# Convolution, differential attention and product-key experts for 512 tokens

A Trainium2 kernel in raw Bass, and a series of changes to it. Each change is traced through the code, then its result is given.

Weights stream in by DMA, Act rounds them to a high part, Pool or Vector forms the low part, and PE adds three products in PSUM, ordered by `raw_in`, `hi_done`, `lo_done` and `blk_done`. Vector picks 16 experts for each of 8 heads from product keys; the first 352 tokens spread their gates into `eg_flat`, while the others gather their expert rows. `gather_u` fills a ring of four `urows` slots, which Vector reduces against `x1e` and `x1t`, with `rows_in` and `rows_used` ordering the slots. Between dots Vector adds up gates that name the same expert (`sum_gates`), and after certain rows Pool writes them out (`put_gates`), held back by `sum_ok`. The dense value groups then use those gates, and `gather_v` fetches the value rows of the other tokens.

## The inputs

The reference program's inputs, by name, type and shape:

~~~text
x: float32 [1, 512, 2048]
p: float32 [1, 1, 512, 256]
w_in: float32 [1, 2048, 9216]
b_gate: float32 [1, 4096]
conv_dw_w: float32 [1, 31, 1, 1024]
conv_dw_b: float32 [1, 1024]
conv_ln_g: float32 [1, 1024]
conv_ln_b: float32 [1, 1024]
conv_w_out: float32 [1, 1024, 2048]
attn_lambda_q1: float32 [1, 64]
attn_lambda_k1: float32 [1, 64]
attn_lambda_q2: float32 [1, 64]
attn_lambda_k2: float32 [1, 64]
attn_subln_g: float32 [1, 128]
attn_w_o: float32 [1, 1024, 2048]
w_out: float32 [1, 2048, 2048]
ln1_g: float32 [1, 2048]
ln1_b: float32 [1, 2048]
peer_w_q: float32 [1, 2048, 2048]
peer_sub_keys: float32 [1, 8, 2, 128, 128]
peer_u: float32 [1, 16384, 2048]
peer_v: float32 [1, 16384, 2048]
ln2_g: float32 [1, 2048]
ln2_b: float32 [1, 2048]
ple_w_proj: float32 [1, 256, 2048]
ple_w_gate: float32 [1, 2048, 2048]
ple_b_gate: float32 [1, 2048]
~~~

## The kernel

This version passes the check below. Parts that the changes do not touch are left out, as marked.

~~~python
from contextlib import ExitStack
import concourse.bass as bass
from concourse import mybir
P = 128
F32 = mybir.dt.float32
F32R = mybir.dt.float32r
U32 = mybir.dt.uint32
ALU = mybir.AluOpType
ACT = mybir.ActivationFunctionType
AX = mybir.AxisListType
D = 2048
T = 512
TT = T // P
KD = D // P
CH = 1024
NH = 8
W = 31
NK = 128
TOPK = 16
PH = 8
ALPHA = 2.0 ** 0.25
LAM0 = 0.2
EPS = 1e-5
# ... lines 24 to 41 left out
NB = B8 + 2 * U8
NU = NB // 2
AHEAD = 4
FIRST_GATE_TAIL = 3 * NH
TD = T - P
NX = 32
TU = TD - NX
NJ = P // NX
NP = PH * TOPK
NRT = 6
PRE = 8
SOFT = 3
POST = PRE + 8 * NRT
RING = 4
NXP = NP // NJ
NUP = NXP + NP
N_TOP, N_REST = 4, 4
NCAND = N_TOP * TOPK + (TOPK - N_TOP) * N_REST
V_ROWS = [(0, 0, 0, 1, 2, 2, 2, 2), (1, 1, 1, 2, 1, 2, 1, 2), (1, 2, 1, 2, 1, 2, 1, 2), (1, 2, 1, 2, 1, 2, 1, 2),
          (1, 1, 1, 2, 1, 1, 1, 2), (1, 2, 1, 2, 1, 2, 1, 2), (1, 1, 1, 1, 0, 0, 0, 0)]
V_EARLY, V_LOOPED, V_EVE, V_LAST = 4, 4, 5, 6
V_PER = sum(V_ROWS[V_LOOPED])
V_START = [sum(sum(r) for r in V_ROWS[:n]) for n in range(V_EARLY + 1)]
V_START += [V_START[V_LOOPED] + 10 * V_PER]
V_START += [V_START[V_EVE] + sum(V_ROWS[V_EVE])]
assert V_START[V_LAST] + sum(V_ROWS[V_LAST]) == NUP
assert V_START[V_LOOPED] % 4 == 0 and 2 * V_PER % 4 == 0 and V_START[V_EARLY - 1] >= NXP
NTG = 24
TILE_DOTS = [j % 4 != 3 for j in range(32)]
POST_DOTS = [j % 5 != 4 and j < 20 for j in range(4 * (64 - POST))]
assert sum(TILE_DOTS) == NTG and NTG * NRT + sum(POST_DOTS) == NUP and NTG % RING == 0
assert NTG < NXP <= 2 * NTG
LAST = TD // P - 1
LANES = TU - LAST * P
MOVES = LANES // NX
NPL = NP * LANES // P
assert LANES % NX == 0 and NP - NPL == NX and LANES + NX == P
SUM_HEADS = [(a, h) for h in range(PH) for a in range(LAST + 1)]
SUM_ORDER = [(a, h * TOPK + k) for a, h in SUM_HEADS for k in range(TOPK)]
SUMS = len(SUM_ORDER) + NP - NPL
SUM_BLOCKS = 136
PUT_HEADS = [(a, h) for h in range(7) for a in (0, 1)] + [(2, 0), (0, 7), (2, 1), (1, 7)]
PUT_HEADS += [(2, h) for h in range(2, NPL // TOPK)]
PUT_ORDER = [(a, h * TOPK + k) for a, h in PUT_HEADS for k in range(TOPK)]
PUTS = len(PUT_ORDER)
PUT_SUM = [SUMS + 1 if a == LAST else SUM_ORDER.index((a, n)) + 1 for a, n in PUT_ORDER]
TILE_PUTS = [NP] * LAST + [NPL]
PUT_ROW = [6 + 150 * j // PUTS for j in range(PUTS)]
LEAD = 2
DVE_LO = B5 + 4 * PRE
C_BIAS, C_LNG, C_LNB, C_SLOPE, NCPAR = W, W + 1, W + 2, W + 3, W + 5
V_LN1G, V_LN1B, V_LN2G, V_LN2B, V_PLEB, V_BG, V_SUB = 0, 16, 32, 48, 64, 80, 112
NPV = 113
def build(nc, ws, xT, pT, cpar, pvec, lamT, keysT, u_tab, v_tab, out):
    out2 = out.rearrange("b t d -> (b t) d")
    gate_sp = nc.dram_tensor("gate_spill", (2 * KD, P, T), F32).ap()
    eg_all = nc.dram_tensor("expert_spill", (NK * P * 2 * TU + P * NX, 1), F32).ap()
    eg_sp = eg_all[0:NK * P * 2 * TU].rearrange("(k p c t) o -> k p c (t o)", k=NK, p=P, c=2)
    eg_flat = eg_all
    with ExitStack() as ctx:
        def sem(name):
            return ctx.enter_context(nc.semaphore(name))
        KB = 1024
        base = 16512
        size = 212832 - 64
        ctx.enter_context(nc.sbuf_tensor("arena", [P, size // 4], F32))
        def at(name, offset, shape, dt=F32):
            n = 4
            for s in shape[1:]:
                n *= s
            assert offset + n <= size, (name, offset + n, size)
            return nc.alloc_sbuf_tensor_at(name, shape, dt, offset=base + offset)
# ... lines 114 to 123 left out
        res = at("res", o_r, [P, KD, T])
        x1e = at("x1e", o_ahi, [P, KD, T])
        x1t = at("x1t", o_alo, [P, KD, T])
        urows = at("urows", o_s, [P, RING, D])
        vrows = at("vrows", o_alo, [P, RING, D])
# ... lines 129 to 137 left out
        def small(name, shape, dt=F32):
            n = 4
            for s in shape[1:]:
                n *= s
            t = at(name, c[0], shape, dt)
            c[0] += (n + 31) // 32 * 32
            return t
# ... lines 145 to 154 left out
        eps = small("eps", [P, 1])
        gcol = small("gcol", [P, TD // P])
        sel = small("sel", [P, NX])
        spare = small("spare", [P, NX])
# ... lines 159 to 212 left out
        c[0] = o_s
        top = small("top", [P, 2, TT, TOPK])
        topi = small("topi", [P, 2, TT, TOPK], U32)
        best = small("best", [P, TT, PH, TOPK])
        bnow = small("bnow", [P, TT, TOPK])
        pnow = small("pnow", [P, TT, TOPK], U32)
        gsum = small("gsum", [P, TT * PH])
        grcp = small("grcp", [P, TT * PH])
        assert c[0] <= o_s + 16 * KB
        c[0] = o_s + 16 * KB
        know = small("know", [P, 2, TT, PH, TOPK])
        bpos = small("bpos", [P, TT, PH, TOPK], U32)
        pick = small("pick", [P, 2, TT, PH, TOPK])
        gn = small("gn", [P, TT, PH, TOPK])
        pab = small("pab", [P, 4, 2 * NP], U32)
        assert c[0] <= o_c
        c[0] = o_after_ln
        pabf = small("pabf", [P, 4, 2 * NP])
        pij = small("pij", [P, 2, 2 * NP])
        term = small("term", [P, 2, 2 * NP])
        assert c[0] <= o_after_ln + 8 * KB
        c[0] = o_phase
        gd = small("gd", [P, NP])
        idf = small("idf", [P, NP])
        idx = small("idx", [P, NP], U32)
        hd = small("hd", [P, NP])
        xg = small("xg", [P, 2, NXP])
        hx = small("hx", [P, NXP])
        gates = small("gates", [P, 2, TD // P, NP])
        goff, gval = gates[:, 0].bitcast(U32), gates[:, 1]
        o_route = c[0]
        gflat = small("gflat", [P, TD // P, NP])
        gone = small("gone", [P, TD // P, NP])
        same = small("same", [P, 4, NP])
        twice = small("twice", [P, NX])
        aside = small("aside", [P, NX])
        xsrc = small("xsrc", [P, 2, NP])
        c[0] = o_route
        hg = small("hg", [P, 2, 2, 2, TU])
        wt = small("wt", [P, 2, TU])
        o_route_end = c[0]
        c[0] = max(c[0], o_after_ln + 8 * KB)
        hst = small("hst", [P, 2, TU])
        msum2 = at("msum2", o_after_ln, [P, T])
        sqo = [sqe, at("sqo1", o_xr, [P, 2, T]), at("sqo2", o_after_ln + 4 * KB, [P, 2, T])]
        sqsum = [at("sqsum0", o_mt, [P, T]), at("sqsum1", o_mt, [P, T]), at("sqsum2", o_after_ln + 2 * KB, [P, T])]
        o_p = c[0]
        c[0] = o_p
        assert c[0] <= size
        c[0] = o_after_ln
        sig = small("sig", [P, 2, T])
        yT = small("yT", [P, 2, T])
        phi = at("phi", c[0], [P, 2, T], F32R)
        yn = small("yn", [P, 2, TT, P])
        assert c[0] >= o_p
        pin = at("pin", c[0], [P, 2, T])
        plo = small("plo", [P, 2, T], F32R)
        assert c[0] <= size
        ps = [ctx.enter_context(nc.psum_tensor(f"bank{i}", [P, T], F32)) for i in range(4)]
        quad = ctx.enter_context(nc.psum_tensor("quad", [P, D], F32))
        ps += [quad[:, i * T:(i + 1) * T] for i in range(4)]
        ps_s, ps_t, ps_x, ps_o = ps[2:4], ps[4:6], ps[6], ps[7]
        raw_in = [sem(f"raw_in{i}") for i in range(4)]
        hi_done = sem("hi_done")
        lo_done = sem("lo_done")
# ... lines 278 to 319 left out
        sum_ok = sem("sum_ok")
        put = [sem(f"put{a}") for a in range(TD // P)]
        packed = sem("packed")
        evac5 = sem("evac5")
# ... lines 324 to 333 left out
        hx_gelu = sem("hx_gelu")
        rows_used = sem("rows_used")
        rows_in = [sem(f"rows_in{i}") for i in range(RING)]
        dots_ok = sem("dots_ok")
# ... lines 338 to 359 left out
        def _(sp):
            def load_unit(u, s):
                nxt = sp.snap(u + 2)
                for half in range(2):
                    sp.wait_ge(lo_done, 2 * u + (half + 1))
                    sp.dma_start(raw[:, s, half], ws[nxt, :, half]).then_inc(raw_in[2 * s + half], 16)
# ... lines 366 to 384 left out
            def load_gates(j, s):
                j = sp.snap(j)
                sp.dma_start(gl[:, s, 0], gate_sp[j]).then_inc(gl_in[s], 16)
                sp.dma_start(gl[:, s, 1], gate_sp[j + KD]).then_inc(gl_in[s], 16)
# ... lines 389 to 401 left out
            def load_x(j, s):
                j = sp.snap(j)
                sp.dma_start(xr[:, s], xT[:, j]).then_inc(xr_in[s], 16)
# ... lines 405 to 416 left out
            def expert_loads(first, n):
                with sp.Fori(0, n) as i:
                    for s in range(2):
                        load_unit(2 * i + first + (B4 // 2 + s), s)
            def load_hg(k, s):
                k2 = sp.snap(k * 2)
                sp.dma_start(hg[:, s], eg_sp[bass.ds(k2, 2)].rearrange("k p c t -> p k c t")
                             ).then_inc(hg_in[s], 16)
            expert_loads(0, U4 // 2 + POST)
# ... lines 426 to 429 left out
            def group_loads(g, first=False, hg_pairs=4):
                for k in range(8):
                    if first and k == 1:
                        for s in range(2):
                            sp.wait_ge(gelu_out[s], 16 * U5 // 2)
                    load_unit(g * 8 + (B6 // 2 + k), k % 2)
                    if k % 2 == 1 and k // 2 < hg_pairs:
                        sp.wait_ge(wt_ok, g * 8 + (8 + k + 1))
                        load_hg(sp.snap(g * 4 + (6 + k // 2)), k // 2 % 2)
# ... lines 439 to 450 left out
        def _(pool):
            nc.gpsimd.memset(ones[:], 1.0)
            nc.gpsimd.memset(eps[:], EPS)
            nc.gpsimd.memset(zero[:], 0.0)
            nc.gpsimd.iota(gcol[:], [[P, TD // P]], base=TU, channel_multiplier=1,
                           allow_small_or_imprecise_dtypes=True)
            nc.gpsimd.iota(spare[:], [[1, NX]], base=NK * P * 2 * TU, channel_multiplier=NX,
# ... lines 458 to 470 left out
            def lo_part(b, s):
                pool.wait_ge(hi_done, b + 1)
                nc.gpsimd.tensor_tensor(wlo[:, s], raw[:, s // 2, s % 2], whi[:, s].bitcast(F32),
                                        ALU.subtract).then_inc(lo_done, 1)
            def lo_parts(first, n):
                with pool.Fori(0, n // 4) as i:
                    for s in range(4):
                        lo_part(4 * i + (first + s), s)
            def sum_squares(i, n):
                for k in range(1, n, 2):
                    pool.wait_ge(ln[i]["sqr"], k + 1)
                    this = sqo[i][:, k // 2 % 2]
                    if k == 1:
                        ad = nc.gpsimd.tensor_copy(sqsum[i][:], this)
                    else:
                        pool.drain()
                        ad = nc.gpsimd.tensor_tensor(sqsum[i][:], sqsum[i][:], this, ALU.add)
                    ad.then_inc(ln[i]["sqr_sum"], 1)
            def spread_picks():
                pool.wait_ge(xsrc_ok, 1)
                for j in range(NJ):
                    pool.dma_start(xg[j * NX:(j + 1) * NX], xsrc[P - NX:P, :, j * NXP:(j + 1) * NXP]
                                   ).then_inc(xg_in, 16)
            def put_gate(a, n):
                if n == 0:
                    pool.wait_ge(zero_out, 16 * NK // 4)
                if n % TOPK == 0 and n:
                    pool.wait_ge(put[a], 16 * n)
                nc.gpsimd.indirect_dma_start(
                    eg_flat, bass.IndirectOffsetOnAxis(ap=goff[:, a, n:n + 1], axis=0),
                    gval[:, a, n:n + 1], None).then_inc(put[a], 16)
            def pack_last():
                for r in range(MOVES):
                    pool.dma_start(gates[LANES:P, :, LAST, r * NX:(r + 1) * NX],
                                   gates[r * NX:(r + 1) * NX, :, LAST, NPL:NP]).then_inc(packed, 16)
                pool.wait_ge(packed, 16 * MOVES)
            def put_gates(n):
                these = [j for j in range(PUTS) if PUT_ROW[j] == n]
                if these:
                    pool.wait_ge(sum_ok, max(PUT_SUM[j] for j in these))
                for j in these:
                    if PUT_ORDER[j] == (LAST, 0):
                        pack_last()
                    put_gate(*PUT_ORDER[j])
            def gather_u():
                for n in range(NUP):
                    if n >= RING:
                        pool.wait_ge(rows_used, n - RING + 1)
                    if n == RING // 2:
                        pool.wait_ge(offs_ok, 1)
                    at_col = xg[:, 0, n:n + 1].bitcast(U32) if n < NXP else idx[:, n - NXP:n - NXP + 1]
                    nc.gpsimd.indirect_dma_start(
                        urows[:, n % RING], None, u_tab,
                        bass.IndirectOffsetOnAxis(ap=at_col, axis=0)).then_inc(rows_in[n % RING], 16)
                    put_gates(n)
            def first_gates():
                for a in range(TD // P):
                    pool.wait_ge(put[a], 16 * TILE_PUTS[a])
                for s in range(2):
# ... lines 530 to 535 left out
            def gather_v():
                pool.wait_ge(blk_done, B6)
                for n in range(NUP):
                    if n >= RING:
                        pool.wait_ge(rows_used, NUP + n - RING + 1)
                    at_col = xg[:, 0, n:n + 1].bitcast(U32) if n < NXP else idx[:, n - NXP:n - NXP + 1]
                    nc.gpsimd.indirect_dma_start(
                        vrows[:, n % RING], None, v_tab,
                        bass.IndirectOffsetOnAxis(ap=at_col, axis=0)).then_inc(rows_in[n % RING], 16)
            lo_parts(0, B4 + AHEAD)
            sum_squares(1, KD)
# ... lines 547 to 557 left out
        def _(pe):
            def three(ps_out, hi, lo, xh, xl, first, last):
                pe.matmul(ps_out, hi, xh, start=first, stop=False)
                pe.matmul(ps_out, hi, xl, start=False, stop=False)
                return pe.matmul(ps_out, lo, xh, start=False, stop=last)
# ... lines 563 to 572 left out
            def norm_mean(i, total):
                pe.wait_ge(ln[i]["sum"], 1)
                pe.matmul(ps_x[:], ones[:], total[:], start=True, stop=True).then_inc(ln[i]["mean"], 1)
            def first_units(b, wait_x):
                for half in range(2):
                    pe.wait_ge(lo_done, b + half + 3)
                    for k in range(8):
                        pe.wait_ge(wait_x, 8 * half + k + 1)
                        t, kk = slice(k * P, (k + 1) * P), 8 * half + k
                        for u in range(2):
                            w = (b + 2 * u + half) % 4
                            mm = three(ps[u][:], whi[:, w, t], wlo[:, w, t], ahi[:, kk], alo[:, kk], kk == 0, kk == KD - 1)
                            if k == 7 and u == 0:
                                mm.then_inc(blk_done, 1)
                mm.then_inc(blk_done, 2)
            def norm_var(i, n):
                for k in range(0, n, 2):
                    pe.wait_ge(ln[i]["sqr"], k + 1)
                    pe.matmul(ps_o[:], ones[:], sqe[:, k // 2 % 2], start=(k == 0), stop=False
                              ).then_inc(ln[i]["sqr_used"], 1)
                pe.wait_ge(ln[i]["sqr_sum"], n // 2)
                pe.matmul(ps_o[:], ones[:], sqsum[i][:], start=False, stop=True).then_inc(ln[i]["sqr_used"], 1)
            def conv_var():
                pe.wait_ge(ln[0]["sqr_sum"], NH)
                pe.matmul(ps_o[:], ones[:], sqsum[0][:], start=True, stop=True).then_inc(ln[0]["sqr_used"], 1)
# ... lines 598 to 610 left out
            def turn_v(h):
                pe.wait_ge(evac1, 8 * h + 5)
                for k in range(TT):
                    mm = pe.transpose(ps_o[:, k * P:(k + 1) * P], vT[:, k * P:(k + 1) * P], ident[:])
                mm.then_inc(vtr_full, 1)
            def turn_a(h, b):
                pe.wait_ge(a_ok, 4 * h + b + 1)
                if b >= 2:
                    pe.wait_ge(aT_ok, 4 * h + b - 1)
                for k in range(b + 1):
                    mm = pe.transpose(ps_t[b % 2][:, k * P:(k + 1) * P], aN[:, k * P:(k + 1) * P], ident[:])
                mm.then_inc(t_full, 1)
# ... lines 623 to 631 left out
            def turn_o(h):
                pe.wait_ge(on_ok, h + 1)
                for k in range(TT):
                    mm = pe.transpose(ps_x[:, k * P:(k + 1) * P], on[:, k * P:(k + 1) * P], ident[:])
                mm.then_inc(oT_full, 1)
            pe.wait_ge(setup_ok, 1)
            def head(h, first=False):
                for n in range(16):
                    if n % 2 == 0:
                        pe.wait_ge(evac1, 8 * h + n // 2 + 1)
                    one_block(16 * h + n, n % 4, n // 2 % 2, n % 2,
                              wait_x=x_pair if first and n < 2 else None)
                    if n == 4:
                        scores(h, 0)
# ... lines 646 to 681 left out
            def branch_unit(j, s, wait_x=False):
                for half, (xh, xl) in enumerate(((swhi, swlo), (oThi, oTlo))):
                    pe.wait_ge(lo_done, 2 * j + (B2 + half + 1))
                    for k in range(8):
                        if wait_x and half == 0:
                            pe.wait_ge(ln[0]["lo_ok"], k + 1)
                        t = slice(k * P, (k + 1) * P)
                        w = 2 * s + half
                        mm = three(ps[w][:], whi[:, w, t], wlo[:, w, t], xh[:, k], xl[:, k], k == 0, k == 7)
                    mm.then_inc(blk_done, 1)
# ... lines 692 to 699 left out
            def out_unit(j, s, first=False):
                if not first:
                    pe.wait_ge(res_ok, j - 1)
                for half in range(2):
                    one_block(2 * j + (B3 + half), 2 * s + half, s, half,
                              wait_x=mix_ok if first and s == 0 else None)
            pe.wait_ge(evac2, U2)
            out_unit(0, 0, first=True)
# ... lines 708 to 713 left out
            def key_scores(hc, s):
                pe.wait_ge(evac4, hc + 1)
                for a in range(TT):
                    mm = pe.matmul(ps_s[s][:, a * P:(a + 1) * P], qs[:, s, a * P:(a + 1) * P],
                                   keys[:, hc], start=True, stop=True)
                mm.then_inc(sc_full, 1)
# ... lines 720 to 736 left out
            def expert_step(i):
                for s in range(2):
                    pe.wait_ge(evac5, i * 2 + (s + 1))
                    for half in range(2):
                        one_block(i * 4 + (B5 + 2 * s + half), 2 * s + half, s, half, n=TU)
# ... lines 742 to 756 left out
            def turn_rows():
                pe.wait_ge(yacc_ok, 1)
                pe.wait_ge(yx_used, 1)
                for q in range(4):
                    for k in range(4):
                        d = slice((4 * q + k) * P, (4 * q + k + 1) * P)
                        mm = pe.transpose(ps[4 + q][:, k * P:(k + 1) * P], yacc[:, d], ident[:])
                mm.then_inc(yacc_full, 1)
# ... lines 765 to 782 left out
            def sum_extra():
                pe.wait_ge(sel_ok, 1)
                pe.wait_ge(yx_ok, 1)
                for k in range(KD):
                    mm = pe.matmul(quad[:, k * NX:(k + 1) * NX], yx[:, k * P:(k + 1) * P], sel[:],
                                   start=True, stop=True)
                mm.then_inc(yx_full, 1)
# ... lines 790 to 814 left out
            def turn_y(m, s):
                pe.wait_ge(y_ok, m + 1)
                pe.wait_ge(yn_ok, m + 1)
                for a in range(TT):
                    mm = pe.transpose(ps_t[s][:, a * P:(a + 1) * P], yT[:, s, a * P:(a + 1) * P], ident[:])
                mm.then_inc(yT_full, 1)
# ... lines 821 to 839 left out
        def _(act):
            def hi_part(b, s, unit=None):
                nxt = b + AHEAD
                act.wait_ge(blk_done, b + 1)
                act.wait_ge(raw_in[s], unit)
                act.activation(whi[:, s], raw[:, s // 2, s % 2], ACT.Copy).then_inc(hi_done, 1)
            def step(b, s):
                hi_part(b, s, (b - s) * 4 + 32)
            def norm_squares(i, n, src):
                act.activation(std[:, 0:1], eps[:], ACT.Sqrt)
                for k in range(n):
# ... lines 851 to 853 left out
                    elif k >= 4:
                        act.wait_ge(ln[i]["sqr_sum" if k % 2 else "sqr_used"], k // 2 - 1)
                    to = sqe[:, k % 2] if i == 0 else (sqo[i] if k % 2 else sqe)[:, k // 2 % 2]
                    act.activation(to, src[:, k], ACT.Square).then_inc(ln[i]["sqr"], 1)
                act.wait_ge(ln[i]["sqr_used"], 1 if i == 0 else n // 2 + 1)
                act.activation(std[:], ps_o[:], ACT.Sqrt, bias=eps[:], scale=1.0 / (n * P)
                               ).then_inc(ln[i]["std_ok"], 1)
# ... lines 861 to 883 left out
            def softmax_exp(h, b):
                act.wait_ge(max_ok, 4 * h + b + 1)
                n = (b + 1) * P
                for m in range(2):
                    e = act.activation(sc[:, m, 0:n], sc[:, m, 0:n], ACT.Exp, bias=nmx[:, m:m + 1],
                                       accum_out=sums[:, m:m + 1])
                act.drain().then_inc(exp_ok, 1)
            def take_aT(h, b):
                act.wait_ge(t_full, 4 * h + b + 1)
                n = (b + 1) * P
                act.copy(aT[:, b % 2, 0:n], ps_t[b % 2][:, 0:n]).then_inc(aT_ok, 1)
            def take_gate(g, bank, slot):
                act.activation(gout[:, slot], ps[bank][:], ACT.Sigmoid, bias=pv[:, bass.ds(g + V_BG, 1)]
                               ).then_inc(evac1, 1)
                act.drain()
                act.dma_start(gate_sp[g], gout[:, slot]).then_inc(gate_out[slot], 16)
            def take_o(h):
                act.wait_ge(oT_full, h + 1)
                act.activation(oTf[:], ps_x[:], ACT.Copy, scale=sub8[:])
                act.drain()
                act.activation(oThi[:, h], oTf[:], ACT.Copy).then_inc(oT_hi, 1)
# ... lines 905 to 992 left out
            act.copy(x1e[:, :, TD:T].rearrange("p k (j t) -> p k j t", j=NJ),
                     res[:, :, TU:TD].unsqueeze(2).broadcast_to((P, KD, NJ, NX))).then_inc(x1e_ok, 1)
            expert_step(0, first=True)
            act.wait_ge(x1e_full, 1)
            act.copy(x1e[:, :, TD:T], quad[:].rearrange("p (k d) -> p k d", k=KD)).then_inc(x1e_ok, 1)
            expert_step(1)
            act.wait_ge(x1t_full, 1)
            act.copy(x1t[:, :, TD:T], quad[:].rearrange("p (k d) -> p k d", k=KD)).then_inc(x1t_ok, 1)
            with act.Fori(2, SOFT) as i:
                expert_step(i)
# ... lines 1003 to 1006 left out
            act.wait_ge(hx_ok, 1)
            act.activation(hx[:], hx[:], ACT.Gelu_apprx_tanh).then_inc(hx_gelu, 1)
            with act.Fori(PRE + 16, 64) as i:
                expert_step(i)
            act.wait_ge(dots_ok, 1)
            act.activation(hd[:], hd[:], ACT.Gelu_apprx_tanh).then_inc(hd_gelu, 1)
            def cast_weights(g, k, q):
                act.wait_ge(wt_ok, g * 8 + (k + 1))
                act.activation(xwhi[q][:, k], wt[:, k % 2], ACT.Copy).then_inc(cast_ok, 1)
            def value_steps(g, q, last=False):
                for b in range(16):
                    step(g * 16 + (B6 + b), b % 4)
                    if b % 2 == 0 and not last:
                        if b == 0:
                            cast_weights(g + 1, 0, 1 - q)
                        if b < 14:
                            cast_weights(g + 1, b // 2 + 1, 1 - q)
# ... lines 1024 to 1028 left out
            def take_e(n, banks):
                for j in range(4):
                    act.wait_ge(blk_done, (B7 + 1, B7 + 2, B7 + 7, B7 + 8)[n])
                    act.copy(eT[:, 4 * n + j], ps[banks[j]][:]).then_inc(evac7, 1)
# ... lines 1033 to 1047 left out
            def ple_pair(i, first=False, last=False):
                for s in range(4):
# ... lines 1050 to 1057 left out
                    if s % 2 == 1:
                        u = s // 2
                        act.activation(sig[:, u], ps[u][:], ACT.Sigmoid,
                                       bias=pv[:, bass.ds(2 * i + (V_PLEB + u), 1)]).then_inc(evac8, 1)
            for s in range(2):
                if s == 0:
# ... lines 1064 to 1079 left out
        def _(dve):
# ... lines 1081 to 1117 left out
            def o_low(h):
                dve.wait_ge(oT_hi, h + 1)
                dve.tensor_tensor(oTlo[:, h], oTf[:], oThi[:, h].bitcast(F32), ALU.subtract
                                  ).then_inc(oT_lo, 1)
# ... lines 1122 to 1182 left out
            def after_conv(k):
                dve.tensor_tensor(swlo[:, k], conv[:, k], swhi[:, k].bitcast(F32), ALU.subtract
                                  ).then_inc(ln[0]["lo_ok"], 1)
# ... lines 1186 to 1214 left out
            def after_ln1(k):
                dve.tensor_tensor(alo[:, k], res[:, k], ahi[:, k].bitcast(F32), ALU.subtract
                                  ).then_inc(ln[1]["lo_ok"], 1)
# ... lines 1218 to 1234 left out
            def add_pairs(first, n, m):
                at = first * TOPK
                dve.tensor_tensor(cand[:, :, at:at + n * m].rearrange("p t (a b) -> p t a b", a=n),
                                  top[:, 0, :, first:first + n].unsqueeze(3).broadcast_to((P, TT, n, m)),
                                  top[:, 1, :, 0:m].unsqueeze(2).broadcast_to((P, TT, n, m)), ALU.add)
            with dve.Fori(0, PH) as h:
# ... lines 1241 to 1245 left out
                dve.tensor_copy(know[:, 1, :, h], topi[:, 1])
                add_pairs(0, N_TOP, TOPK)
                add_pairs(N_TOP, TOPK - N_TOP, N_REST)
                dve.drain()
                best16(bnow, pnow, cand, cand2)
                dve.tensor_copy(best[:, :, h], bnow[:])
                dve.tensor_copy(bpos[:, :, h], pnow[:])
            dve.drain()
            rows = best[:].rearrange("p t h k -> p (t h) k")
            grows = gn[:].rearrange("p t h k -> p (t h) k")
            dve.tensor_tensor(grows, rows, rows[:, :, 0:1].broadcast_to((P, TT * PH, TOPK)), ALU.subtract
                              ).then_inc(soft_in, 1)
            def decode(t):
                tiles = slice(t, t + 2)
                pos = bpos[:, tiles].rearrange("p t h k -> p (t h k)")
                dve.tensor_scalar(pab[:, 0], pos, 4, None, ALU.logical_shift_right)
                dve.tensor_scalar(pab[:, 1], pos, TOPK - 1, None, ALU.bitwise_and)
                dve.tensor_scalar(pab[:, 2], pos, 2, None, ALU.logical_shift_right)
                dve.tensor_scalar(pab[:, 3], pos, N_REST - 1, None, ALU.bitwise_and)
                dve.drain()
                dve.tensor_copy(pabf[:], pab[:])
                dve.drain()
                dve.tensor_scalar(pij[:, 0], pabf[:, 2], float(N_TOP * TOPK // N_REST), None, ALU.is_ge)
                dve.tensor_scalar(pabf[:, 2], pabf[:, 2], float(N_TOP * TOPK // N_REST - N_TOP), None, ALU.subtract)
                dve.drain()
                dve.tensor_tensor(pabf[:, 2:4], pabf[:, 2:4], pabf[:, 0:2], ALU.subtract)
                dve.drain()
                dve.tensor_tensor(pabf[:, 2:4], pabf[:, 2:4], pij[:, 0:1].broadcast_to((P, 2, 2 * NP)), ALU.mult)
                dve.drain()
                dve.tensor_tensor(pij[:], pabf[:, 0:2], pabf[:, 2:4], ALU.add)
                dve.drain()
                for i in range(TOPK):
                    for cc in range(2):
                        this = pick[:, cc, tiles].rearrange("p t h k -> p (t h) k")
                        dve.scalar_tensor_tensor(
                            this if i == 0 else term[:, cc].rearrange("p (r k) -> p r k", k=TOPK),
                            pij[:, cc].rearrange("p (r k) -> p r k", k=TOPK), float(i),
                            know[:, cc, tiles].rearrange("p t h k -> p (t h) k")[:, :, i:i + 1]
                            .broadcast_to((P, 2 * PH, TOPK)), ALU.is_equal, ALU.mult)
                    dve.drain()
                    if i:
# ... lines 1287 to 1295 left out
            dve.drain()
            dve.tensor_tensor(grows, grows, grcp[:].unsqueeze(2).broadcast_to((P, TT * PH, TOPK)), ALU.mult)
            dve.drain()
            i1n, i2n = pick[:, 0], pick[:, 1]
            mine = TU // P
            assert TU % P == P - NX and mine == 2
            dve.scalar_tensor_tensor(idf[:], i1n[:, mine].rearrange("p h k -> p (h k)"), float(NK),
                                     i2n[:, mine].rearrange("p h k -> p (h k)"), ALU.mult, ALU.add)
# ... lines 1304 to 1308 left out
            dve.scalar_tensor_tensor(idf[:], i1n[:, last].rearrange("p h k -> p (h k)"), float(NK),
                                     i2n[:, last].rearrange("p h k -> p (h k)"), ALU.mult, ALU.add)
            dve.drain()
            dve.tensor_copy(idx[:], idf[:])
            dve.tensor_copy(gd[:], gn[:, last].rearrange("p h k -> p (h k)"))
            dve.drain()
            decode(0)
            dense = slice(0, TD // P)
            dve.scalar_tensor_tensor(gflat[:].rearrange("p a n -> p (a n)"),
                                     i2n[:, dense].rearrange("p a h k -> p (a h k)"), float(NK),
                                     i1n[:, dense].rearrange("p a h k -> p (a h k)"), ALU.mult, ALU.add)
            dve.tensor_copy(gone[:].rearrange("p a n -> p (a n)"),
                            gn[:, dense].rearrange("p a h k -> p (a h k)"))
            dve.drain()
            for a in range(TD // P):
                dve.tensor_scalar(gflat[:, a], gflat[:, a], 2.0 * TU, gcol[:, a:a + 1], ALU.mult, ALU.add)
            dve.drain()
            dve.tensor_copy(goff[:].rearrange("p a n -> p (a n)"), gflat[:].rearrange("p a n -> p (a n)"))
            dve.drain().then_inc(offs_ok, 1)
            dve.wait_ge(xg_in, 16 * NJ)
            def lo_part(b, s):
                dve.wait_ge(hi_done, b + 1)
                dve.tensor_tensor(wlo[:, s], raw[:, s // 2, s % 2], whi[:, s].bitcast(F32),
                                  ALU.subtract).then_inc(lo_done, 1)
            def dot(n, m, s):
                dve.wait_ge(rows_in[s], 16 * m + 16)
                rows = urows[:, s].rearrange("p (k d) -> p k d", k=KD)
                dve.scalar_tensor_tensor(rows, rows, 1.0, x1t[:, :, TD:T], ALU.mult, ALU.mult,
                                         accum_out=hd[:, bass.ds(n, 1)]).then_inc(rows_used, 1)
            def extra_dot(n):
                dve.wait_ge(rows_in[n % RING], 16 * (n // RING) + 16)
                rows = urows[:, n % RING].rearrange("p (k d) -> p k d", k=KD)
                dve.scalar_tensor_tensor(rows, rows, 1.0, x1e[:, :, TD:T], ALU.mult, ALU.mult,
                                         accum_out=hx[:, n:n + 1]).then_inc(rows_used, 1)
                if n == NXP - 1:
                    dve.drain().then_inc(hx_ok, 1)
            def find_equal(j):
                n = NPL + j - len(SUM_ORDER)
                dve.scalar_tensor_tensor(same[:, j % 4, 0:NPL], gflat[:, LAST, 0:NPL], gflat[:, LAST, n:n + 1],
                                         ones[:, 0:NPL], ALU.is_equal, ALU.mult, accum_out=twice[:, n - NPL:n - NPL + 1]
                                         ).then_inc(sum_ok, 1)
                if j < SUMS - 1:
                    return
                dve.drain()
                dve.tensor_scalar(twice[:], twice[:], 1.0, None, ALU.min)
                dve.tensor_tensor(aside[:], spare[:], gflat[:, LAST, NPL:NP], ALU.subtract)
                dve.drain()
                dve.tensor_tensor(aside[:], aside[:], twice[:], ALU.mult)
                dve.drain()
                dve.tensor_tensor(aside[:], aside[:], gflat[:, LAST, NPL:NP], ALU.add)
                dve.drain()
                dve.tensor_copy(goff[:, LAST, NPL:NP], aside[:])
                dve.drain().then_inc(sum_ok, 1)
            def sum_gate(j):
                if j >= len(SUM_ORDER):
                    find_equal(j)
                    return
                a, n = SUM_ORDER[j]
                here = slice(0, NP if a == LAST else n // TOPK * TOPK + TOPK)
                dve.scalar_tensor_tensor(same[:, j % 4, here], gflat[:, a, here], gflat[:, a, n:n + 1], gone[:, a, here],
                                         ALU.is_equal, ALU.mult, accum_out=gval[:, a, n:n + 1]
                                         ).then_inc(sum_ok, 1)
            def sum_gates(block):
                dve.drain()
                for j in range(SUMS * block // SUM_BLOCKS, min(SUMS, SUMS * (block + 1) // SUM_BLOCKS)):
                    sum_gate(j)
            def expert_tile(t, extra=False):
                n = 0
                def next_dot():
                    nonlocal n
                    if extra and NTG * t + n < NXP:
                        extra_dot(NTG * t + n)
                    else:
                        dot(NTG * t + (n - NXP), NTG // RING * t + n // RING, n % RING)
                    n += 1
                for j, with_dot in enumerate(TILE_DOTS):
                    lo_part(32 * t + (DVE_LO + LEAD + j), (j + LEAD) % 4)
                    sum_gates(32 * t + j)
                    if with_dot:
                        next_dot()
            dve.wait_ge(x1e_ok, 2)
            dve.wait_ge(x1t_ok, 1)
            dve.wait_ge(lo_done, DVE_LO)
            for j in range(LEAD):
                lo_part(DVE_LO + j, j)
            expert_tile(0, extra=True)
            expert_tile(1, extra=True)
            expert_tile(2)
            dve.wait_ge(hx_gelu, 1)
            dve.tensor_tensor(hx[:], hx[:], xg[:, 1], ALU.mult)
            for t in range(3, NRT):
                expert_tile(t)
            n = NTG * NRT
            for j, with_dot in enumerate(POST_DOTS):
                if B5 + 4 * POST + LEAD + j < B6:
                    lo_part(B5 + 4 * POST + LEAD + j, (j + LEAD) % 4)
                sum_gates(32 * NRT + j)
                if with_dot:
                    dot(n - NXP, n // RING, n % RING)
                    n += 1
            dve.drain().then_inc(dots_ok, 1)
            def weights_product(g, k, ahead=False):
                s = k // 2 % 2
                dve.drain()
                if ahead:
                    dve.wait_ge(hg_first[s], g * 32 + 16 * (k // 4 + 1))
                else:
                    dve.wait_ge(hg_in[s], g * 32 + 16 * (k // 4 - 2))
                dve.tensor_tensor(wt[:, k % 2], hg[:, s, k % 2, 0], hg[:, s, k % 2, 1], ALU.mult).then_inc(wt_ok, 1)
            def weights_low(g, k, q):
                dve.wait_ge(cast_ok, g * 8 + (k - 7))
                dve.tensor_tensor(xwlo[q][:, k], wt[:, k % 2], xwhi[q][:, k].bitcast(F32), ALU.subtract
                                  ).then_inc(w_ok, 1)
            def weights_here(k):
                weights_product(0, k, ahead=True)
                dve.drain()
                dve.tensor_copy(xwhi[0][:, k], wt[:, k % 2])
                dve.drain()
                dve.tensor_tensor(xwlo[0][:, k], wt[:, k % 2], xwhi[0][:, k].bitcast(F32), ALU.subtract
                                  ).then_inc(w_ok, 1)
            def add_rows(r, m, s):
                dve.drain()
                dve.wait_ge(rows_in[s], 16 * m + (16 + 16 * NUP // RING))
                w = hd[:, bass.ds(r - NXP, 1)]
                dve.scalar_tensor_tensor(yacc[:], vrows[:, s], w, yacc[:], ALU.mult, ALU.add
                                         ).then_inc(rows_used, 1)
            def add_early(r):
                dve.drain()
                dve.wait_ge(rows_in[r % RING], 16 * (r // RING) + (16 + 16 * NUP // RING))
                n, rows = r % NXP, vrows[:, r % RING]
                y, w = (yx, hx[:, n:n + 1]) if r < NXP else (yacc, hd[:, n:n + 1])
                if n == 0:
                    dve.tensor_scalar(y[:], rows, w, None, ALU.mult).then_inc(rows_used, 1)
                else:
                    dve.scalar_tensor_tensor(y[:], rows, w, y[:], ALU.mult, ALU.add).then_inc(rows_used, 1)
                if r == NXP - 1:
                    dve.drain().then_inc(yx_ok, 1)
            for k in range(8):
# ... lines 1447 to 1452 left out
            dve.wait_ge(hd_gelu, 1)
            dve.tensor_tensor(hd[:], hd[:], gd[:], ALU.mult)
            def add_values(g, q, kind, i=0):
                first, eve, last = kind == 0, kind == V_EVE, kind == V_LAST
                if eve:
                    dve.wait_ge(yx_full, 1)
                    r = res[:, :, TU:TD]
                    dve.scalar_tensor_tensor(r, r, ALPHA, quad[:, 0:KD * NX].rearrange("p (k t) -> p k t", k=KD),
                                             ALU.mult, ALU.add)
                    dve.drain().then_inc(yx_used, 1)
                for u in range(8):
                    ahead = not last or u < 6
                    if not last:
# ... lines 1466 to 1471 left out
                        if u < 7:
                            weights_product(g + 1, u + 1, ahead=first and u < 3)
                    dve.wait_ge(blk_done, g * 16 + (B6 + 2 * u + 2))
                    for n in range(2):
                        r = res[:, 2 * u + n, 0:TU]
                        p = ps[2 * ((u + 1) % 2) + n][:, 0:TU]
                        if first:
                            ad = dve.scalar_tensor_tensor(r, r, ALPHA, p, ALU.mult, ALU.add)
                        else:
                            ad = dve.tensor_tensor(r, r, p, ALU.add)
                    ad.then_inc(evac6, 1)
                    if ahead:
                        lo_part(g * 16 + (B6 + 2 * u + 4), 2 * u % 4)
                    if last:
                        for n in range(2):
                            dve.drain()
                            if u == 0 and n == 0:
                                dve.tensor_copy(msum2[:, 0:TU], res[:, 0, 0:TU])
                            else:
                                dve.tensor_tensor(msum2[:, 0:TU], msum2[:, 0:TU], res[:, 2 * u + n, 0:TU], ALU.add)
                    start = V_START[kind] + sum(V_ROWS[kind][:u])
                    for r in range(start, start + V_ROWS[kind][u]):
                        if kind < V_EARLY:
                            add_early(r)
                        elif kind == V_LOOPED:
                            r += q * V_PER
                            add_rows(2 * V_PER * i + r, V_PER // 2 * i + r // RING, r % RING)
                        else:
                            add_rows(r, r // RING, r % RING)
                    if last and u == 3:
# ... lines 1502 to 1524 left out
            def after_ln2(k):
                dve.tensor_tensor(alo[:, k], res[:, k], ahi[:, k].bitcast(F32), ALU.subtract
                                  ).then_inc(ln[2]["lo_ok"], 1)
# ... lines 1528 to 1534 left out
def kernel(**inputs):
# ... lines 1536 to 1539 left out
    def units(w):
        return w.reshape(2, 8, P, -1, P).transpose(3, 2, 0, 1, 4).reshape(-1, P, 2, 1024)
# ... lines 1542 to 1556 left out
    def chunks(x):
        return x.reshape(-1, P).T
# ... lines 1559 to 1577 left out
    args = [nc.dram_tensor(n, x.shape, F32, kind="ExternalInput").ap() for n, x in arrays.items()]
    args.append(nc.dram_tensor("y", (1, T, D), F32, kind="ExternalOutput").ap())
# ... lines 1580 to 1583 left out
~~~

## The check

Each version is built for the chip and then run in the instruction-level simulator with its race detector on. The run must end, and the outputs must be finite and agree with the reference within bounds. A version can fail by a data race (a PSUM bank conflict among them), a semaphore race, a deadlock, NaN or inf, wrong values, a read of memory that it has not written, or a refusal by the build. The simulator fills memory that was never written with NaN and refuses most reads of bytes that still belong to an earlier tile.

## Change 1, to the kernel above

~~~diff
--- before.py
+++ after.py
@@ -249,7 +249,10 @@
         xsrc = small("xsrc", [P, 2, NP])
         c[0] = o_route
         hg = small("hg", [P, 2, 2, 2, TU])
+        o_wt = c[0]
         wt = small("wt", [P, 2, TU])
+        hd_b = at("hd_b", o_wt, [P, NP])
+        hx_b = at("hx_b", o_wt + 4 * NP, [P, NXP])
         o_route_end = c[0]
         c[0] = max(c[0], o_after_ln + 8 * KB)
         hst = small("hst", [P, 2, TU])
@@ -1330,17 +1333,28 @@
                 dve.wait_ge(hi_done, b + 1)
                 dve.tensor_tensor(wlo[:, s], raw[:, s // 2, s % 2], whi[:, s].bitcast(F32),
                                   ALU.subtract).then_inc(lo_done, 1)
+            def two_parts(rows, tokens, h, h_b):
+                c = KD // 2
+                dve.scalar_tensor_tensor(rows[:, 0:c], rows[:, 0:c], 1.0, tokens[:, 0:c, TD:T], ALU.mult, ALU.mult,
+                                         accum_out=h)
+                dve.scalar_tensor_tensor(rows[:, c:], rows[:, c:], 1.0, tokens[:, c:, TD:T], ALU.mult, ALU.mult,
+                                         accum_out=h_b).then_inc(rows_used, 1)
             def dot(n, m, s):
                 dve.wait_ge(rows_in[s], 16 * m + 16)
                 rows = urows[:, s].rearrange("p (k d) -> p k d", k=KD)
-                dve.scalar_tensor_tensor(rows, rows, 1.0, x1t[:, :, TD:T], ALU.mult, ALU.mult,
-                                         accum_out=hd[:, bass.ds(n, 1)]).then_inc(rows_used, 1)
+                if n % 2 == 0:
+                    tokens = quad[:].rearrange("p (k d) -> p k d", k=KD)
+                    dve.scalar_tensor_tensor(rows, rows, 1.0, tokens, ALU.mult, ALU.mult,
+                                             accum_out=hd[:, n:n + 1]).then_inc(rows_used, 1)
+                else:
+                    two_parts(rows, x1t, hd[:, n:n + 1], hd_b[:, n:n + 1])
             def extra_dot(n):
                 dve.wait_ge(rows_in[n % RING], 16 * (n // RING) + 16)
                 rows = urows[:, n % RING].rearrange("p (k d) -> p k d", k=KD)
-                dve.scalar_tensor_tensor(rows, rows, 1.0, x1e[:, :, TD:T], ALU.mult, ALU.mult,
-                                         accum_out=hx[:, n:n + 1]).then_inc(rows_used, 1)
+                two_parts(rows, x1e, hx[:, n:n + 1], hx_b[:, n:n + 1])
                 if n == NXP - 1:
+                    dve.drain()
+                    dve.tensor_tensor(hx[:], hx[:], hx_b[:], ALU.add)
                     dve.drain().then_inc(hx_ok, 1)
             def find_equal(j):
                 n = NPL + j - len(SUM_ORDER)
@@ -1406,6 +1420,9 @@
                 if with_dot:
                     dot(n - NXP, n // RING, n % RING)
                     n += 1
+            dve.drain()
+            odd = hd[:].rearrange("p (n two) -> p n two", two=2)[:, :, 1]
+            dve.tensor_tensor(odd, odd, hd_b[:].rearrange("p (n two) -> p n two", two=2)[:, :, 1], ALU.add)
             dve.drain().then_inc(dots_ok, 1)
             def weights_product(g, k, ahead=False):
                 s = k // 2 % 2
~~~

This change splits each extra dot and each odd dot into two half-width products whose second sums go to hx_b and hd_b, and makes even dots read their tokens from quad. Two things are to be checked: whether quad keeps the values copied into x1t until the last even dot has read it, and whether the bytes of wt under hd_b and hx_b have no other use until both final additions.

Act waits `x1t_full`, copies `quad` into `x1t[:, :, TD:T]` and raises `x1t_ok`. Vector waits `dve.wait_ge(x1t_ok, 1)` before its first dot, so PE's fill and Act's read precede every even dot. PE's `expert_step` passes `s`, 0 or 1, to `one_block`, and `quad` is `ps[4]` to `ps[7]`. The next printed fill is `sum_extra`, which waits `yx_ok`; Vector raises that in `add_early`, behind all 160 dots. `turn_rows` waits `yx_used`, later still. The even dots therefore read the copied values.

From `o_route`, `hg` takes 8 * 352 * 4 = 11264 bytes and `gflat` to `xsrc` 6400, so `o_wt` lies past both; `hst` starts no lower than `o_route_end`. `hd_b` and `hx_b` use 512 + 128 of `wt`'s 2816 bytes. The scratch of `decode` is finished before the drain that raises `offs_ok`, on the same engine. `weights_product` first writes `wt` after the `odd` addition and its drain. All 32 columns of `hx_b` are written, and only the odd columns of `hd_b`, which are written, are read.

Verdict: it passes the check.

Result: the version passed the check.

## Change 2, to the kernel above

~~~diff
--- before.py
+++ after.py
@@ -79,10 +79,8 @@
 SUM_HEADS = [(a, h) for h in range(PH) for a in range(LAST + 1)]
 SUM_ORDER = [(a, h * TOPK + k) for a, h in SUM_HEADS for k in range(TOPK)]
 SUMS = len(SUM_ORDER) + NP - NPL
-SUM_BLOCKS = 136
-PUT_HEADS = [(a, h) for h in range(7) for a in (0, 1)] + [(2, 0), (0, 7), (2, 1), (1, 7)]
-PUT_HEADS += [(2, h) for h in range(2, NPL // TOPK)]
-PUT_ORDER = [(a, h * TOPK + k) for a, h in PUT_HEADS for k in range(TOPK)]
+SUM_BLOCKS = 150
+PUT_ORDER = [(a, n) for a, n in SUM_ORDER if a < LAST] + [(LAST, n) for n in range(NPL)]
 PUTS = len(PUT_ORDER)
 PUT_SUM = [SUMS + 1 if a == LAST else SUM_ORDER.index((a, n)) + 1 for a, n in PUT_ORDER]
 TILE_PUTS = [NP] * LAST + [NPL]
@@ -243,7 +241,7 @@
         o_route = c[0]
         gflat = small("gflat", [P, TD // P, NP])
         gone = small("gone", [P, TD // P, NP])
-        same = small("same", [P, 4, NP])
+        same = small("same", [P, 3, NP])
         twice = small("twice", [P, NX])
         aside = small("aside", [P, NX])
         xsrc = small("xsrc", [P, 2, NP])
@@ -494,7 +492,7 @@
             def put_gate(a, n):
                 if n == 0:
                     pool.wait_ge(zero_out, 16 * NK // 4)
-                if n % TOPK == 0 and n:
+                if n % TOPK == 0 and n and a < LAST:
                     pool.wait_ge(put[a], 16 * n)
                 nc.gpsimd.indirect_dma_start(
                     eg_flat, bass.IndirectOffsetOnAxis(ap=goff[:, a, n:n + 1], axis=0),
@@ -1344,7 +1342,7 @@
                     dve.drain().then_inc(hx_ok, 1)
             def find_equal(j):
                 n = NPL + j - len(SUM_ORDER)
-                dve.scalar_tensor_tensor(same[:, j % 4, 0:NPL], gflat[:, LAST, 0:NPL], gflat[:, LAST, n:n + 1],
+                dve.scalar_tensor_tensor(same[:, j % 3, 0:NPL], gflat[:, LAST, 0:NPL], gflat[:, LAST, n:n + 1],
                                          ones[:, 0:NPL], ALU.is_equal, ALU.mult, accum_out=twice[:, n - NPL:n - NPL + 1]
                                          ).then_inc(sum_ok, 1)
                 if j < SUMS - 1:
@@ -1365,7 +1363,7 @@
                     return
                 a, n = SUM_ORDER[j]
                 here = slice(0, NP if a == LAST else n // TOPK * TOPK + TOPK)
-                dve.scalar_tensor_tensor(same[:, j % 4, here], gflat[:, a, here], gflat[:, a, n:n + 1], gone[:, a, here],
+                dve.scalar_tensor_tensor(same[:, j % 3, here], gflat[:, a, here], gflat[:, a, n:n + 1], gone[:, a, here],
                                          ALU.is_equal, ALU.mult, accum_out=gval[:, a, n:n + 1]
                                          ).then_inc(sum_ok, 1)
             def sum_gates(block):
~~~

This change reorders PUT_ORDER, spreads the sums over 150 blocks, cuts same to three slots, and limits the wait on put between heads to tiles before LAST. Two things are to be checked: whether writes of different LAST heads to eg_flat need no order among themselves, and whether no slot of same is written twice between two drains.

`PUT_ORDER` ends with the 96 columns of `LAST`, six heads of sixteen. With `a < LAST` in the condition, `pool.wait_ge(put[a], 16 * n)` is skipped for all of them. Columns 31 and 32 are entries 287 and 288, and `PUT_ROW` gives row 128 for both, so two heads' writes leave Pool back to back. The `is_equal` sums exist because two heads of a token can pick one expert; then `goff` is equal and both writes hit one element of `eg_flat`. Row 128's `rows_used` wait of 125 speaks of rows 0 to 124, all gathered before column 31 was put.

The Trainium skill's "DMA: Bandwidth & Descriptors" states that two DMAs through one engine are not ordered in their writes; only the completion semaphore orders them. Writes of two heads that are this close race where their offsets are equal. For `LAST`, `here` spans all `NP` columns, so duplicates carry equal sums and a chip would store the same number; the check's rule is what breaks.

`same` holds: 416 sums over 150 blocks give two or three consecutive `j` after each `dve.drain()`, distinct modulo 3.

Verdict: it fails with a data race.

Result: the version failed with a data race.

~~~text
RaceCondition: Single-core race (core 0)
WRITE(expert_spill) without proper synchronization with prior op WRITE(expert_spill) that updates put2 to 448, but this WRITE only waited on put2 >= 384. Both are SDMA packets (numbered per (queue, engine) ring, over the whole run, in the order their producers registered them): prior is packet #417 on SWDGE queue 0 (qPoolDynamic) engine 13; current is packet #427 on SWDGE queue 0 (qPoolDynamic) engine 13: same ring (engine 13), but no packet from #417 up to (not including) #427 carries DMB or WB, and a bit on the later packet itself orders nothing before it. Remedy: DMB or WB on the earlier pa [cut]
[cut]
~~~

## Change 3, to the kernel above

~~~diff
--- before.py
+++ after.py
@@ -79,10 +79,8 @@
 SUM_HEADS = [(a, h) for h in range(PH) for a in range(LAST + 1)]
 SUM_ORDER = [(a, h * TOPK + k) for a, h in SUM_HEADS for k in range(TOPK)]
 SUMS = len(SUM_ORDER) + NP - NPL
-SUM_BLOCKS = 136
-PUT_HEADS = [(a, h) for h in range(7) for a in (0, 1)] + [(2, 0), (0, 7), (2, 1), (1, 7)]
-PUT_HEADS += [(2, h) for h in range(2, NPL // TOPK)]
-PUT_ORDER = [(a, h * TOPK + k) for a, h in PUT_HEADS for k in range(TOPK)]
+SUM_BLOCKS = 150
+PUT_ORDER = [(a, n) for a, n in SUM_ORDER if a < LAST] + [(LAST, n) for n in range(NPL)]
 PUTS = len(PUT_ORDER)
 PUT_SUM = [SUMS + 1 if a == LAST else SUM_ORDER.index((a, n)) + 1 for a, n in PUT_ORDER]
 TILE_PUTS = [NP] * LAST + [NPL]
@@ -243,7 +241,7 @@
         o_route = c[0]
         gflat = small("gflat", [P, TD // P, NP])
         gone = small("gone", [P, TD // P, NP])
-        same = small("same", [P, 4, NP])
+        same = small("same", [P, 3, NP])
         twice = small("twice", [P, NX])
         aside = small("aside", [P, NX])
         xsrc = small("xsrc", [P, 2, NP])
@@ -1344,7 +1342,7 @@
                     dve.drain().then_inc(hx_ok, 1)
             def find_equal(j):
                 n = NPL + j - len(SUM_ORDER)
-                dve.scalar_tensor_tensor(same[:, j % 4, 0:NPL], gflat[:, LAST, 0:NPL], gflat[:, LAST, n:n + 1],
+                dve.scalar_tensor_tensor(same[:, j % 3, 0:NPL], gflat[:, LAST, 0:NPL], gflat[:, LAST, n:n + 1],
                                          ones[:, 0:NPL], ALU.is_equal, ALU.mult, accum_out=twice[:, n - NPL:n - NPL + 1]
                                          ).then_inc(sum_ok, 1)
                 if j < SUMS - 1:
@@ -1365,7 +1363,7 @@
                     return
                 a, n = SUM_ORDER[j]
                 here = slice(0, NP if a == LAST else n // TOPK * TOPK + TOPK)
-                dve.scalar_tensor_tensor(same[:, j % 4, here], gflat[:, a, here], gflat[:, a, n:n + 1], gone[:, a, here],
+                dve.scalar_tensor_tensor(same[:, j % 3, here], gflat[:, a, here], gflat[:, a, n:n + 1], gone[:, a, here],
                                          ALU.is_equal, ALU.mult, accum_out=gval[:, a, n:n + 1]
                                          ).then_inc(sum_ok, 1)
             def sum_gates(block):
~~~

This change puts all gates of the first two tiles before those of LAST, spreads the sums over 150 blocks, and cuts same to three slots. Two things are to be checked: whether each sum_ok wait in put_gates can be met with the rows gather_u has already issued, and whether every sum_gates block writes each slot of same at most once between drains.

Row r below 144 is dotted in block 4 * (r // 3) + r % 3, and each block runs `sum_gates` before its dot. With Pool held in `put_gates(n)`, rows 0 to n are issued, so Vector still runs the sums of row n + 1's block. Row 19 starts the third head, entry 32, and waits for 49 sums; block 26 brings 416 * 27 // 150 = 74. Row 101 starts the head at entry 224, also puts entry 225, and waits for 338; block 136 brings 379. Each further 32 entries ask 48 more sums and bring about 50, so the margin never closes. The first `LAST` entry is 256, at row 115, and waits for 417; block 149 raises it after the dots of rows 0 to 111, all issued. The last entry falls on row 155, below 160.

`sum_gates` begins with `dve.drain()` and takes `j` from 416 * block // 150 up to the next such bound, two or three consecutive values. Three consecutive `j` give three different values of `j % 3`, so no slot of `same` is written twice between drains. Blocks from 150 on are empty.

Verdict: it passes the check.

Result: the version passed the check.

## Change 4, on top of change 3

~~~diff
--- before.py
+++ after.py
@@ -82,7 +82,7 @@
 SUM_BLOCKS = 150
 PUT_ORDER = [(a, n) for a, n in SUM_ORDER if a < LAST] + [(LAST, n) for n in range(NPL)]
 PUTS = len(PUT_ORDER)
-PUT_SUM = [SUMS + 1 if a == LAST else SUM_ORDER.index((a, n)) + 1 for a, n in PUT_ORDER]
+PUT_SUM = [SUMS if a == LAST else SUM_ORDER.index((a, n)) + 1 for a, n in PUT_ORDER]
 TILE_PUTS = [NP] * LAST + [NPL]
 PUT_ROW = [6 + 150 * j // PUTS for j in range(PUTS)]
 LEAD = 2
~~~

This change lowers the sum_ok count that put_gates awaits for entries of LAST from SUMS + 1 to SUMS. Two things are to be checked: whether all gval sums of LAST are complete when sum_ok reaches SUMS, and whether the copy of aside into goff[:, LAST, NPL:NP] is ordered before the reads in pack_last.

`SUMS` is 384 + 32 = 416. The 384 gate sums come first in `j`, and the 128 for `LAST` are among them; the next 32 increments are the comparisons of `find_equal`. At `sum_ok` 416 all `gval` sums of `LAST` have been raised, so the first place holds.

The comparison with `j` 415 raises 416. Only after it do Vector's minimum, subtraction, product and addition run, then `dve.tensor_copy(goff[:, LAST, NPL:NP], aside[:])`, and the drain that raises 417. Row 115 is gathered once row 111, dotted in block 148, is used, while the sums end in block 149; Pool can already stand at the wait when 416 arrives. `pack_last` then reads `gates[r * NX:(r + 1) * NX, :, LAST, NPL:NP]`, whose first plane is `goff`: partitions 0 to 95, columns 96 to 127. Vector's copy writes those bytes and waits on nothing from `packed`, so read and write race.

Whichever whole offset is moved, its `gval` is the full sum that its duplicates also store, so the stored number would not change; the check's ordering rule is what breaks.

Verdict: it fails with a data race.

Result: the version failed with a data race.

~~~text
RaceCondition: Single-core race (core 0)
WRITE(gates_143) without proper synchronization with prior op READ(gates_143) that updates packed to 16, but this WRITE only waited on packed >= 0. The prior op is SDMA packets on SWDGE queue 0 (qPoolDynamic) engines 0,1,2,3,4,5,6,7,8,9,10,11,12,13,14,15 (#376 on engine 0).
Prior Instruction I-2437 :  PL DMACopy wait:S[sum_ok]>=416 out=[dt.float32@gates_143_set+73984:[[768, 32], [384, 2], [1, 32]]] in=[dt.float32@gates_143_set+352:[[768, 32], [384, 2], [1, 32]]] queue=qPoolDynamic mode=Copy oob_is_err=True cce_op=AluOpType.bypass single_packet=False ant_dge_precooked=False  update:S[packed]+=16
Current Instruction I-13950 : DVE TensorCopy out=[dt.uint32@gates_143_set+352:[[768, 128], [1, 32]]] in=[dt.float32@aside_148_set:[[32, 128], [1, 32]]] 
~~~
